# A change to a kernel

A Trainium2 kernel in Tile. Each change is traced through the code before it is run; then its result is given, and at the end why.

## The inputs

From the reference program:

~~~python
D_MODEL = 1024
BATCH = 1
SEQ = 512
DEPTH = 1
DEC_BATCH = 1
DEC_SEQ = 2048
PAST_LEN = 128
GRID_W = 64
D_MIX = D_MODEL
HEAD_DIM = 64
NA_HEADS = 4
NA_ROWS = 8
NA_COLS = 16
NA_WIDTH = NA_HEADS * HEAD_DIM
FN_GROUPS = 4
FN_GROUP_DIM = 64
FN_WIDTH = FN_GROUPS * FN_GROUP_DIM
MLA_HEADS = 4
MLA_Q_LORA = 256
MLA_KV_LORA = 128
MLA_NOPE = 64
MLA_ROPE = 32
MLA_V = 64
MLA_WIDTH = MLA_HEADS * MLA_V
MLA_Q_BLOCK = 128
ROPE_THETA = 10000.0
SGU_HEADS = 4
SGU_HEAD_DIM = 64
SGU_WIDTH = SGU_HEADS * SGU_HEAD_DIM
SGU_CHUNK = 128
D_IN = 3 * NA_WIDTH + FN_WIDTH + MLA_Q_LORA + MLA_KV_LORA + MLA_ROPE + 2 * SGU_WIDTH
D_FF = 2816
CONV_WIDTH = 3
ALPHA = (2 * DEPTH) ** 0.25
BETA = (8 * DEPTH) ** -0.25
LN_EPS = 1e-5
RMS_EPS = 1e-6
kernel_name = 'hymba_natten_fnet_mla_gmlp_encoder'
_drawn_inputs = setup_inputs
def setup_inputs(seed: int = 0) -> dict:
    key = jax.random.key(seed)
    ks = jax.random.split(key, 23)
    def nrm(k, shape, scale):
        return jax.random.normal(k, shape, jnp.float32) * scale
    L = DEPTH
    return {
        'x_prompt': nrm(ks[0], (BATCH, SEQ, D_MODEL), 1.0),
        'x_sample': nrm(ks[1], (DEC_BATCH, DEC_SEQ, D_MODEL), 1.0),
        'emb_ln_g': 1.0 + nrm(ks[2], (D_MODEL,), 0.05),
        'emb_ln_b': nrm(ks[3], (D_MODEL,), 0.02),
        'w_in': nrm(ks[4], (L, D_MODEL, D_IN), D_MODEL ** -0.5),
        'na_rpb': nrm(ks[5], (L, NA_HEADS, 2 * NA_ROWS - 1, 2 * NA_COLS - 1), 0.1),
        'mla_q_g': 1.0 + nrm(ks[6], (L, MLA_Q_LORA), 0.05),
        'w_uq': nrm(ks[7], (L, MLA_Q_LORA, MLA_HEADS, MLA_NOPE + MLA_ROPE), MLA_Q_LORA ** -0.5),
        'mla_kv_g': 1.0 + nrm(ks[8], (L, MLA_KV_LORA), 0.05),
        'w_ukv': nrm(ks[9], (L, MLA_KV_LORA, MLA_HEADS, MLA_NOPE + MLA_V), MLA_KV_LORA ** -0.5),
        'sgu_ln_g': 1.0 + nrm(ks[10], (L, SGU_WIDTH), 0.05),
        'sgu_ln_b': nrm(ks[11], (L, SGU_WIDTH), 0.02),
        'sgu_w': nrm(ks[12], (L, SGU_HEADS, SGU_CHUNK, SGU_CHUNK), SGU_CHUNK ** -0.5),
        'sgu_b': 1.0 + nrm(ks[13], (L, SGU_HEADS, SGU_CHUNK), 0.05),
        'w_out': nrm(ks[14], (L, D_MIX, D_MODEL), BETA * D_MIX ** -0.5),
        'ln1_g': 1.0 + nrm(ks[15], (L, D_MODEL), 0.05),
        'ln1_b': nrm(ks[16], (L, D_MODEL), 0.02),
        'w_up': nrm(ks[17], (L, D_MODEL, 2 * D_FF), D_MODEL ** -0.5),
        'conv_w': nrm(ks[18], (L, CONV_WIDTH, 2 * D_FF), 0.5),
        'conv_b': nrm(ks[19], (L, 2 * D_FF), 0.02),
        'w_down': nrm(ks[20], (L, D_FF, D_MODEL), BETA * D_FF ** -0.5),
        'ln2_g': 1.0 + nrm(ks[21], (L, D_MODEL), 0.05),
        'ln2_b': nrm(ks[22], (L, D_MODEL), 0.02),
    }
def setup_inputs(seed=0):
    import zlib
    import numpy as np
    out = dict(_drawn_inputs(seed))
    spreads = {}
    factors = {'emb_ln_b': 2.767,
     'na_rpb': 34.79,
     'mla_q_g': 8.0,
     'mla_kv_g': 8.0,
     'sgu_ln_g': 25.965,
     'sgu_ln_b': 45.545,
     'sgu_b': 18.979,
     'ln1_b': 2.792,
     'conv_b': 7.609,
     'ln2_b': 2.835}
    for name, (base, spread) in spreads.items():
        noise = np.random.default_rng([zlib.crc32(name.encode()), seed]).standard_normal(out[name].shape)
        drawn = base * np.exp(spread * noise) if base else spread * noise
        out[name] = __import__('jax').numpy.asarray(drawn.astype(out[name].dtype))
    for name, factor in factors.items():
        out[name] = (out[name] * factor).astype(out[name].dtype)
    return out
~~~

## The kernel

This version passes the check below. Parts that the changes do not touch are left out, as marked.

~~~python
import math
import numpy as np
import concourse.bass as bass
import concourse.tile as tile
from concourse import mybir
from concourse.masks import make_identity
F32 = mybir.dt.float32
F32R = mybir.dt.float32r
AF = mybir.ActivationFunctionType
ALU = mybir.AluOpType
AX = mybir.AxisListType
P = 128
D = 1024
KD = D // P
SEQS = ((0, 512), (1, 2048))
D_IN = 1952
D_FF = 2816
NF = D_FF // P
GRID_W = 64
ALPHA = 2.0 ** 0.25
LN_EPS = 1e-5
RMS_EPS = 1e-6
BIG = 1e30
RO = 5
RSZ = 800
NA_TYPES = {"A": (0, 384, 0), "B": (384, 512, -4), "C": (896, 384, -4), "P": (1280, 256, 0)}
NA_COLS = 1536
CW = (0, 8, 24, 32)
BLOCKS = ([(1, t) for t in range(5)], [(1, t) for t in range(5, 10)], [(1, t) for t in range(10, 15)],
          [(1, 15)] + [(0, t) for t in range(4)])
XW = 644
def shape_constants():
# ... lines 33 to 37 left out
    c["rope_c"] = np.tile(np.concatenate([cos.T, cos.T], axis=0), (4, 1))
    c["rope_s"] = np.tile(np.concatenate([-sin.T, sin.T], axis=0), (4, 1))
    def cs(a, b, n):
        k = (a * b) % n
        th = 2.0 * np.pi * k.astype(np.float64) / n
        return np.cos(th), np.sin(th)
    i64, i128 = np.arange(64), np.arange(128)
    C, S = cs(i64[:, None], i64[None, :], 64)
# ... lines 46 to 50 left out
    C, S = cs(i128[:, None], i128[None, :], 128)
    c["dft1"] = np.concatenate([C, -S, S, C], axis=1)
    for s, T in SEQS:
        B = T // P
        CB = P // B
        p = np.arange(P)
        C, S = cs((p % B)[:, None], i128[None, :], T)
        c[f"tw{s}"] = np.concatenate([C, C, S, -S], axis=1)
        C, S = cs(np.arange(B)[:, None], np.arange(B)[None, :], B)
# ... lines 60 to 68 left out
    for t, (q0, k0, rows) in {"A": (0, 0, 32), "B": (8, 4, 32), "C": (24, 20, 32), "P": (0, 0, 8)}.items():
# ... lines 70 to 81 left out
def bcast(ap, n):
    return bass.AP(ap.tensor, ap.offset, [list(ap.ap[0]), [0, n]] + [list(x) for x in ap.ap[1:]])
def rows(ap, n=P):
    return bass.AP(ap.tensor, ap.offset, [[0, n]] + [list(x) for x in ap.ap])
def weave(*gens):
    live = list(gens)
    while live:
        for g in list(live):
            if next(g, live) is live:
                live.remove(g)
class Builder:
    def __init__(self, tc, I, outs):
        self.tc, self.nc, self.I, self.outs = tc, tc.nc, I, outs
        self.uid = 0
    def t(self, pool, shape, tag, dt=F32, bufs=None):
        self.uid += 1
        kw = {} if bufs is None else {"bufs": bufs}
        return pool.tile(shape, dt, tag=tag, name=f"{tag}_{self.uid}", **kw)
    def load(self, out, in_):
        self.nc.sync.dma_start(out, in_)
    def store(self, out, in_):
        self.nc.sync.dma_start(out, in_)
    def hi(self, out, src, eng):
        nc = self.nc
        if eng == "act":
            nc.scalar.copy(out, src)
        elif eng == "dve":
            nc.vector.tensor_copy(out, src)
        else:
            nc.gpsimd.tensor_scalar(out, src, 1.0, 0.0, op0=ALU.mult, op1=ALU.add)
    def split(self, src, hi, lo, hi_eng="pool", lo_eng="pool"):
        nc = self.nc
        self.hi(hi, src, hi_eng)
        e = nc.gpsimd if lo_eng == "pool" else nc.vector
        e.tensor_tensor(lo, src, hi.bitcast(F32), op=ALU.subtract)
    def evac(self, ps, hi, lo):
        self.split(ps, hi, lo, "act", "dve")
    def mm3(self, ps, wh, wl, xh, xl, first, last):
        mm = self.nc.tensor.matmul
        mm(ps, wh, xh, start=first, stop=False)
        mm(ps, wh, xl, start=False, stop=False)
        mm(ps, wl, xh, start=False, stop=last)
    def rstd(self, small, out, var, eps, scale, tag):
        nc = self.nc
        s = self.t(small, list(out.shape), tag + "s")
        nc.scalar.activation(s, var, AF.Sqrt, bias=eps, scale=scale)
        nc.vector.reciprocal(out, s)
    def normalize(self, small, x, tag):
        nc = self.nc
        st = self.t(small, [P, 2, 6], tag + "st")
        for i in range(2):
            nc.vector.bn_stats(st[:, i], x[:, i * 512:(i + 1) * 512])
        mv = self.t(small, [P, 2], tag + "mv")
        nc.vector.bn_aggr(mv, st)
        r = self.t(small, [P, 1], tag + "r")
        self.rstd(small, r, mv[:, 1:2], self.eps_ln, 1.0, tag)
        nc.vector.tensor_scalar(x, x, mv[:, 0:1], r, op0=ALU.subtract, op1=ALU.mult)
    def affine(self, x, g, b, eng="pool"):
        e = self.nc.gpsimd if eng == "pool" else self.nc.vector
        e.tensor_tensor(x, x, g, op=ALU.mult)
        e.tensor_tensor(x, x, b, op=ALU.add)
    def build(self):
        tc, nc, I = self.tc, self.nc, self.I
        with tc.tile_pool(name="cst", bufs=1, reuse_waits="tile") as cst, tc.tile_pool(name="scr", bufs=1, space=bass.MemoryType.DRAM) as scr:
# ... lines 146 to 151 left out
            def const(v, tag):
                a = self.t(cst, [P, 1], tag)
                nc.vector.memset(a, v)
                return a
# ... lines 156 to 177 left out
            with tc.tile_pool(name="arena", bufs=1, reuse_waits="tile") as self.A:
                self.phase1()
                psum = tc.tile_pool(name="p2p", bufs=1, space=bass.MemoryType.PSUM, reuse_waits="tile")
                self.pp = pp = psum.__enter__()
                with tc.tile_pool(name="mps", bufs=2, reuse_waits="tile") as s1, \
                        tc.tile_pool(name="ffw", bufs=1, reuse_waits="tile") as w2, \
                        tc.tile_pool(name="ffs", bufs=2, reuse_waits="tile") as s2:
                    weave(self.mla_prep(s1), self.fourier(w2, s2))
                with tc.tile_pool(name="mls", bufs=2, reuse_waits="tile") as ms:
                    mla = self.mla(ms)
                    self.natten(mla)
                    wr = tc.tile_pool(name="wring", bufs=1, side="right", reuse_waits="tile")
                    self.wr = wr.__enter__()
                    pre = tc.tile_pool(name="pre", bufs=1, side="right", reuse_waits="tile")
# ... lines 192 to 194 left out
            with tc.tile_pool(name="p4x", bufs=1, reuse_waits="tile") as xp:
# ... lines 196 to 200 left out
            psum.__exit__(None, None, None)
    def a(self, i, shape, dt=F32):
        return self.t(self.A, shape, f"a{i}", dt)
    def phase1(self):
        tc, nc, I = self.tc, self.nc, self.I
        w_in = I["w_in"][0].rearrange("(k p) n -> p k n", p=P)
        with tc.tile_pool(name="p1w", bufs=1, reuse_waits="tile") as wp, tc.tile_pool(name="p1x", bufs=1, reuse_waits="tile") as xp, \
                tc.tile_pool(name="p1s", bufs=2, reuse_waits="tile") as sp, \
                tc.tile_pool(name="p1p", bufs=1, space=bass.MemoryType.PSUM, reuse_waits="tile") as pp:
# ... lines 210 to 215 left out
            def load_w(i):
                f, c0, n = min(i, 13), max(i - 13, 0) * P, 32 if i == 15 else P
                s0 = src_off[i]
                raw = self.t(xp, [P, KD, P], "uv", bufs=2)
                self.load(raw[:, :, :n], w_in[:, :, s0:s0 + n])
                self.split(raw[:, :, :n], wh[f][:, :, c0:c0 + n], wl[f][:, :, c0:c0 + n], "act", "dve" if i < 4 or i % 2 else "pool")
# ... lines 222 to 225 left out
            def sgu_consts():
                self.load(sg, rows(I["sgu_ln_g"][0]))
                self.load(sb, rows(I["sgu_ln_b"][0]))
                for h in range(4):
                    self.load(bsb[64 * (h % 2):64 * (h % 2) + 64, h // 2], rows(I["sgu_b"][0, h], 64))
                wraw = self.t(xp, [P, 4, P], "uv", bufs=2)
                self.load(wraw, I["sgu_w"][0].rearrange("h p q -> p h q"))
                ps = self.t(pp, [P, 4, P], "tr", bufs=2)
                for h in range(4):
                    nc.tensor.transpose(ps[:, h], wraw[:, h], self.ident)
                nc.scalar.copy(wsT, ps)
            def conv_consts():
                raw = self.t(xp, [2 * NF, 4, P], "uv", bufs=2)
                for i in range(3):
                    self.load(raw[:, i], I["conv_w"][0, i].rearrange("(f p) -> f p", p=P))
                self.load(raw[:, 3], I["conv_b"][0].rearrange("(f p) -> f p", p=P))
                ps = self.t(pp, [P, 4, 2 * NF], "tr", bufs=2)
                for i in range(4):
                    nc.tensor.transpose(ps[:, i], raw[:, i], self.ident[:2 * NF, :2 * NF])
                nc.scalar.copy(self.cc, ps)
# ... lines 246 to 262 left out
            def turn(b):
                xh, xl = [], []
                for k in range(KD):
                    ps = self.t(pp, [P, 512], "tr", bufs=2)
                    for t in range(4):
                        nc.tensor.transpose(ps[:, t * P:(t + 1) * P], xs[b][t][:, k * P:(k + 1) * P], self.ident)
                    xh.append(self.t(xp, [P, 512], "xTh", F32R, bufs=9))
                    xl.append(self.t(xp, [P, 512], "xTl", F32R, bufs=9))
                    self.evac(ps, xh[k], xl[k])
                xT[b] = xh, xl
# ... lines 273 to 361 left out
    def mla_prep(self, sp):
        tc, nc, I, pp = self.tc, self.nc, self.I, self.pp
# ... lines 364 to 366 left out
        def scaled(raw, g, hi, lo):
            nc.gpsimd.tensor_scalar(hi, raw, g, 0.0, op0=ALU.mult, op1=ALU.add)
            nc.vector.scalar_tensor_tensor(lo, raw, g, hi.bitcast(F32), op0=ALU.mult, op1=ALU.subtract)
        uq = I["w_uq"][0].rearrange("(k p) h e -> p k h e", p=P)
        wraw = self.a(11, [P, 3, 512])
        raw = wraw[:, 0:2]
# ... lines 373 to 392 left out
        for s, T in SEQS:
            for b in range(T // 512):
# ... lines 395 to 424 left out
                def qproj(m):
                    ps = self.t(pp, [P, 512], "s", bufs=3)
                    for k in range(2):
                        sl = slice(m * P, (m + 1) * P)
                        self.mm3(ps, uqh[:, k, sl], uql[:, k, sl], ch[:, k], cl[:, k], k == 0, k == 1)
                    return ps
# ... lines 431 to 463 left out
                nc.gpsimd.tensor_tensor(kro[:, :, 0:16], x1, cb, op=ALU.mult)
                nc.gpsimd.tensor_tensor(tmp[:, :, 0:16], x2, sn, op=ALU.mult)
                nc.gpsimd.tensor_tensor(kro[:, :, 16:32], x1, sn, op=ALU.mult)
                nc.gpsimd.tensor_tensor(tmp[:, :, 16:32], x2, cb, op=ALU.mult)
                nc.gpsimd.tensor_tensor(kro[:, :, 0:16], kro[:, :, 0:16], tmp[:, :, 0:16], op=ALU.subtract)
                nc.gpsimd.tensor_tensor(kro[:, :, 16:32], kro[:, :, 16:32], tmp[:, :, 16:32], op=ALU.add)
                ps = self.t(pp, [P, 512], "t", bufs=3)
                for t in range(4):
                    nc.tensor.transpose(ps[0:32, t * P:(t + 1) * P], kro[:, t], self.ident)
                q = self.t(sp, [P, 512], "q", bufs=3)
                nc.scalar.copy(q[0:32], ps[0:32])
                self.store(self.Kr[s][:, tsl], q[0:32])
                yield
    def natten(self, nxt):
        with self.tc.tile_pool(name="naw", bufs=1, reuse_waits="tile") as wp, self.tc.tile_pool(name="nas", bufs=2, reuse_waits="tile") as sp:
            self.natten_body(wp, sp, nxt)
    def natten_body(self, wp, sp, ahead):
        nc, I, pp = self.nc, self.I, self.pp
        rt = self.t(wp, [4, RSZ // 32, 32], "rt")
        nc.vector.memset(rt, 0.0)
        self.load(rt[:, RO:RO + 15, 0:31], I["na_rpb"][0])
        nc.vector.tensor_scalar(rt, rt, -1.0, None, op0=ALU.mult)
        self.store(self.R, rt.rearrange("h a b -> h (a b)"))
        zero = self.t(wp, [P, 512], "zero", F32R)
        nc.vector.memset(zero.bitcast(F32), 0.0)
        grid = lambda a: a.rearrange("p (r c) -> p r c", c=GRID_W)
        na_mask = I["na_mask"].rearrange("p (a b) -> p a b", a=3)
        CFG = [dict(T=512, nr=8, types="P", ch0=(0,), lo=1280, n=256, ilo=(0, 0), nrep=(1, 1)),
# ... lines 492 to 495 left out
        def raw(s, j, i):
            a = self.a((3, 4)[cnt["raw"] % 2], [P, CFG[s]["T"]])
            cnt["raw"] += 1
            self.load(a, self.z[s][2 * i + j])
            return a
        def prologue_qk(s, j, eng):
            T, nrt = CFG[s]["T"], len(CFG[s]["types"])
            qraw, kraw = raw(s, j, 0), raw(s, j, 1)
            ix = ((11, 12, 0, 1), (2, 5, 6, 7))[j]
            qh, ql = [self.a(x, [P, nrt, 4, P], F32R) for x in ix[:2]]
            kh, kl = [self.a(x, [P, T], F32R) for x in ix[2:]]
            for i in range(nrt):
                src = qraw.rearrange("p (i r c q) -> p i c r q", r=8, c=4, q=16)[:, i]
                dh, dl = [a[:, i].rearrange("p c (r q) -> p c r q", q=16)[:, :, ::-1, ::-1] for a in (qh, ql)]
                self.split(src, dh, dl, "act", "dve" if s == 0 or j == 0 else "pool")
            self.split(kraw, kh, kl, "act", eng)
            st["qk", s, j] = (qh, ql, kh, kl)
            st["v", s, j] = raw(s, j, 2)
        def prologue_v(s, j, c):
# ... lines 515 to 522 left out
            for k0 in range(0, nch, 4):
                n = min(4, nch - k0)
                ps = self.t(pp, [P, 4, 2, 64], "t", bufs=3)
                for k in range(n):
                    kk = k0 + k
                    nc.tensor.transpose(ps[:, k].rearrange("p h d -> p (h d)"), vc[:, kk * P:(kk + 1) * P], self.ident)
                ksl = slice(k0, k0 + n)
                nc.scalar.copy(vr[:, ksl, :, 0], ps[:, :n])
                nc.vector.tensor_tensor(vr[:, ksl, :, 1], ps[:, :n], vp[:, ksl, :, 0], op=ALU.subtract)
            st["vr", s, j, c] = vr
        def table(s, j, c, hh):
            C = CFG[s]
# ... lines 535 to 544 left out
            for ty in sorted(set(C["types"])):
                off, n, ro = NA_TYPES[ty]
                a0 = h * RSZ + (RO + ro) * 32 - 8 * ct
                self.load(tbl[:, off - lo_c:off - lo_c + n],
                          bass.AP(self.R.tensor, self.R.offset + a0, [[32, 8], [1, 16], [1, n]]))
            (nc.gpsimd if s else nc.vector).tensor_tensor(tbl, tbl, st["mask"], op=ALU.add)
            st["tbl", s, h, ct] = tbl
        def scores(u):
            s, j, c, hh, i = u
            C = CFG[s]
            h, ct = 2 * j + hh, (0, 1, 1, 2)[c]
            hs = slice(64 * hh, 64 * hh + 64)
            qh, ql, kh, kl = st["qk", s, j]
            off, n, _ = NA_TYPES[C["types"][i]]
            off -= C["lo"]
            c0 = C["ch0"][i]
            ps = self.t(pp, [P, 512], "s", bufs=3)
            ksl = [grid(a)[hs, 4 * c0:4 * c0 + n // 32, CW[c]:CW[c] + 32] for a in (kh, kl)]
            self.mm3(ps[:, :n], qh[hs, i, c], ql[hs, i, c], ksl[0], ksl[1], True, True)
            E = self.t(sp, [P, 512], "E", bufs=5)
            m = self.t(sp, [P, 1], "nam", bufs=6)
            nc.vector.tensor_tensor_reduce(E[:, :n], ps[:, :n], st["tbl", s, h, ct][:, off:off + n], 1.0, self.high,
                                           op0=ALU.add, op1=ALU.min, accum_out=m)
            sm = self.t(sp, [P, 1], "nasm", bufs=6)
            nc.scalar.activation(E[:, :n], E[:, :n], AF.Exp, bias=m, scale=-1.0, accum_out=sm)
            r = self.t(sp, [P, 1], "nar", bufs=6)
            nc.vector.reciprocal(r, sm)
            nc.gpsimd.tensor_scalar(E[:, :n], E[:, :n], r, 0.0, op0=ALU.mult, op1=ALU.add)
            st["E", u] = E
        def flip(u):
            s, j, c, hh, i = u
            C = CFG[s]
# ... lines 577 to 581 left out
            E = st.pop(("E", u))
# ... lines 583 to 589 left out
        def values(s, j, c, hh):
            C = CFG[s]
            nrt, nch = len(C["types"]), C["nr"] // 4
            ph, pl = st.pop(("p", s, j, c, hh))
            vr = st["vr", s, j, c]
            v = lambda k: vr[:, k, hh].rearrange("p a d -> p (a d)")
            po = self.t(pp, [P, 512], "o", bufs=2)
            if nrt > 1:
                nc.tensor.matmul(po, v(0), zero, start=True, stop=False)
            for k in range(nch):
                w = C["nrep"][k] * P
                a0 = k * 256 + C["ilo"][k] * P
                osl = po[:, C["ilo"][k] * P:C["ilo"][k] * P + w]
                nc.tensor.matmul(osl, v(k), ph[:, a0:a0 + w], start=k == 0 and nrt == 1, stop=False)
                nc.tensor.matmul(osl, v(k), pl[:, a0:a0 + w], start=False, stop=k == nch - 1)
            if c == 0 and hh == 0:
                st["oT"] = self.t(sp, [P, C["T"]], "oT", bufs=1)
            nn = nrt * P
            hs, ho = slice(64 * hh, 64 * hh + 64), slice(64 - 64 * hh, 128 - 64 * hh)
            hb = self.t(sp, [P, 512], "hb", bufs=1)
            nc.scalar.copy(hb[hs, :nn], po[ho, :nn])
            dst = st["oT"].rearrange("p (r c q) -> p r c q", c=4, q=16)[hs, :, c]
            nc.vector.tensor_tensor(dst, po[hs, :nn].rearrange("p (r q) -> p r q", q=16),
                                    hb[hs, :nn].rearrange("p (r q) -> p r q", q=16), op=ALU.add)
            if c == 3 and hh == 1:
                self.store(self.mix[s][P * j:P * j + P], st["oT"])
        groups = [(s, j, c, hh) for s in range(2) for j in range(2) for c in range(4) for hh in range(2)]
        LAG = 3
        pend = []
        units = [g + (i,) for g in groups for i in range(len(CFG[g[0]]["types"]))]
        prologue_qk(0, 0, "dve")
        prologue_v(0, 0, 0)
        table(0, 0, 0, 0)
        for x in range(len(units) + LAG + 1):
            if x < len(units):
                u = units[x]
                s, j, c, hh, i = u
                if i == 0:
                    gi = groups.index(u[:4])
                    nxt = groups[gi + 1] if gi + 1 < len(groups) else None
                    if nxt:
                        if nxt[3] == 0 and nxt[2] > 0:
                            prologue_v(*nxt[:3])
                        if nxt[2] == 0 and nxt[3] == 0:
                            prologue_v(*nxt[:3])
                        table(*nxt)
                    if c == 1 and hh == 0 and (s, j) != (1, 1):
                        nj = (0, 1) if (s, j) == (0, 0) else (1, 0) if (s, j) == (0, 1) else (1, 1)
                        st["want"] = nj
                    if c == 3 and hh == 0 and (s, j) != (1, 1):
                        prologue_qk(*st["want"], "pool")
                scores(u)
                if x == len(units) - 12:
                    next(ahead)
            if pend and pend[0][0] <= x:
                values(*pend.pop(0)[1])
            y = x - LAG
            if 0 <= y < len(units):
                flip(units[y])
                s, j, c, hh, i = units[y]
                if i == len(CFG[s]["types"]) - 1:
                    pend.append((x + 1, (s, j, c, hh)))
        for p in pend:
            values(*p[1])
    def fourier(self, wp, sp):
        tc, nc, I, pp = self.tc, self.nc, self.I, self.pp
        def table(name, n):
            raw = self.t(wp, [P, n], "raw_" + name[:4])
            self.load(raw, I[name])
            hi = self.t(wp, [P, n], "h_" + name, F32R)
            lo = self.t(wp, [P, n], "l_" + name, F32R)
            self.split(raw, hi, lo)
            return hi, lo
        d0 = table("dft0", 256)
        d1 = table("dft1", 512)
        d2 = [table(f"dft2{s}", 256) for s, _ in SEQS]
        for s, T in SEQS:
            B = T // P
            CB = P // B
            tw = self.t(wp, [P, 512], "tw", bufs=2)
            self.load(tw, I[f"tw{s}"])
            for j in range(2):
# ... lines 672 to 675 left out
                for i in range(0, T, 512):
                    self.split(f[:, i:i + 512], fh[:, i:i + 512], fl[:, i:i + 512], "act", "pool")
                zh = self.t(sp, [P, 256, B], "zh", F32R, bufs=1)
                zl = self.t(sp, [P, 256, B], "zl", F32R, bufs=1)
                fv = [a.rearrange("p (t b) -> p t b", b=B) for a in (fh, fl)]
                for b in range(0, B, 2):
                    ps = self.t(pp, [P, 2, 256], "s", bufs=3)
                    for i in range(2):
                        lh, ll = fv[0][:, :, b + i], fv[1][:, :, b + i]
                        nc.tensor.matmul(ps[:, i], lh, d0[0], start=True, stop=False)
                        nc.tensor.matmul(ps[:, i], lh, d0[1], start=False, stop=False)
                        nc.tensor.matmul(ps[:, i], ll, d0[0], start=False, stop=True)
                    oh, ol = [a[:, :, b:b + 2].rearrange("p x t -> p t x") for a in (zh, zl)]
                    self.evac(ps, oh, ol)
                zv = [a.rearrange("p (g r c) b -> p g r (c b)", g=2, r=2) for a in (zh, zl)]
                nct = 64 // CB
                for q4 in range(2 * nct // 4):
                    Yh = self.t(sp, [P, 4, 2, P], "Yh", F32R)
                    Yl = self.t(sp, [P, 4, 2, P], "Yl", F32R)
                    for q2 in range(2):
                        ps = self.t(pp, [P, 2, 2, P], "t", bufs=3)
                        for q in range(2):
                            x = q4 * 4 + q2 * 2 + q
                            g, ct = x // nct, x % nct
                            o = ps[:, q].rearrange("p r k -> p (r k)")
                            for ri in range(2):
                                zsl = [a[:, g, ri, ct * P:(ct + 1) * P] for a in zv]
                                dsl = [a[:, ri * 256:(ri + 1) * 256] for a in d1]
                                self.mm3(o, zsl[0], zsl[1], dsl[0], dsl[1], ri == 0, ri == 1)
                        A = self.t(sp, [P, 2, 2, P], "A", bufs=2)
                        Bm = self.t(sp, [P, 2, 2, P], "Bm", bufs=2)
                        ta = tw[:, 0:256].rearrange("p (r k) -> p r k", r=2)
                        tb = tw[:, 256:512].rearrange("p (r k) -> p r k", r=2)
                        nc.vector.tensor_tensor(A, ps, bcast(ta, 2), op=ALU.mult)
                        nc.vector.tensor_tensor(Bm, ps[:, :, ::-1], bcast(tb, 2), op=ALU.mult)
                        (nc.gpsimd if s == 1 and j == 1 else nc.vector).tensor_tensor(A, A, Bm, op=ALU.add)
                        qs = slice(2 * q2, 2 * q2 + 2)
                        nc.scalar.copy(Yh[:, qs], A)
                        nc.vector.tensor_tensor(Yl[:, qs], A, Yh[:, qs].bitcast(F32), op=ALU.subtract)
                    po = self.t(pp, [P, 4, P], "o", bufs=2)
                    for ri in range(2):
                        dsl = [a[:, ri * P:(ri + 1) * P] for a in d2[s]]
                        self.mm3(po, dsl[0], dsl[1], Yh[:, :, ri], Yl[:, :, ri], ri == 0, ri == 1)
                    ob = self.t(sp, [P, 4, P], "ob")
                    nc.scalar.copy(ob, po)
                    m = self.mix[s]
                    x0 = j * 2 * nct + q4 * 4
                    self.store(bass.AP(m.tensor, m.offset + (256 + x0 * CB) * T, [[P, P], [CB * T, 4], [1, P]]), ob)
                    yield
    def mla(self, sp):
        nc, pp = self.nc, self.pp
        QG = 256
        units = [(s, h, g, q) for s, T in SEQS[::-1] for h in range(4) for g in range(T // QG) for q in range(2)]
        K, V, Q, E, PT, PO = {}, {}, {}, {}, {}, {}
        nk = lambda s: SEQS[s][1] // 512
        cnt = {"K": 0, "V": 0, "E": 0, "PT": 0}
        ring = {"K": (11, 12, 0), "V": (1, 9), "E": (3, 4, 8), "PT": (10, 2, 5, 6, 7)}
        def slot(name, shape, dt):
            r = ring[name]
            i = r[cnt[name] % len(r)]
            cnt[name] += 1
            return self.a(i, shape, dt)
        def load_k(s, h, c):
            csl = slice(c * 512, c * 512 + 512)
            raw = self.t(sp, [P, 512], "raw", bufs=3)
            self.load(raw[0:64], self.K[s][h // 2, 64 * (h % 2):64 * (h % 2) + 64, csl])
            self.load(raw[64:96], self.Kr[s][:, csl])
            if c % 2 == 0:
                K[s, h] = K.get((s, h), []) + [slot("K", [96, 2, min(2, nk(s)), 512], F32R)]
            k = K[s, h][c // 2][:, :, c % 2]
            self.split(raw[0:96], k[:, 0], k[:, 1], "act", "dve" if h == 0 else "pool")
            K[s, h, c] = k
        def load_v(s, h):
            n = nk(s)
            v = slot("V", [P, 4 * n, 2, 64], F32R)
            for c in range(n):
                raw = self.t(sp, [P, 4, 64], "raw", bufs=3)
                self.load(raw, self.V[s][c * 512:c * 512 + 512, 64 * h:64 * h + 64].rearrange("(t p) e -> p t e", p=P))
                t4 = slice(4 * c, 4 * c + 4)
                self.split(raw, v[:, t4, 0], v[:, t4, 1], "act", "pool")
            V[s, h] = v
        def load_q(s, h, g):
            gsl = slice(g * QG, g * QG + QG)
            raw = self.t(sp, [P, QG], "raw", bufs=3)
            self.load(raw[0:64], self.Q[s][h // 2, 64 * (h % 2):64 * (h % 2) + 64, gsl])
            self.load(raw[64:96], self.Q[s][2, 32 * h:32 * h + 32, gsl])
            q = self.t(sp, [96, 2, QG], "Q", F32R, bufs=3)
            self.split(raw[0:96], q[:, 0], q[:, 1])
            Q[s, h, g] = q
        def scores(u, c):
            s, h, g, q = u
            if c == 0:
                E[u] = (slot("E", [P, 512 * nk(s)], F32), self.t(sp, [P, nk(s)], "m4", bufs=3))
            e, m4 = E[u]
            qsl = slice(q * P, (q + 1) * P)
            qt, kt = Q[s, h, g], K[s, h, c]
            ps = self.t(pp, [P, 512], "s", bufs=3)
            self.mm3(ps, qt[:, 0, qsl], qt[:, 1, qsl], kt[:, 0], kt[:, 1], True, True)
            nc.vector.tensor_scalar(e[:, c * 512:c * 512 + 512], ps, 1.0, self.low, op0=ALU.mult, op1=ALU.max,
                                    accum_out=m4[:, c:c + 1])
        def softmax(u):
            s, h, g, q = u
            e, m = E[u]
            rq = self.rq[s][:, g * (QG // P) + q:g * (QG // P) + q + 1]
            if nk(s) > 1:
                m = self.t(sp, [P, 1], "mm", bufs=3)
                nc.vector.tensor_reduce(m, E[u][1], axis=AX.X, op=ALU.max)
            nm = self.t(sp, [P, 1], "mnm", bufs=3)
            nc.vector.tensor_scalar(nm, m, rq, -1.0, op0=ALU.mult, op1=ALU.mult)
            sm = self.t(sp, [P, 1], "msm", bufs=3)
            nc.scalar.activation(e, e, AF.Exp, bias=nm, scale=rq, accum_out=sm)
            r = self.t(sp, [P, 1], "mrc", bufs=3)
            nc.vector.reciprocal(r, sm)
            nc.gpsimd.tensor_scalar(e, e, r, 0.0, op0=ALU.mult, op1=ALU.add)
        def turn(u, c):
            s, h, g, q = u
            if q == 0:
                pt2 = slot("PT", [P, 2, 4, QG], F32R)
                PT[s, h, g, c] = [pt2[:, 0], pt2[:, 1]]
            e = E[u][0]
            ph, pl = [x[:, :, q * P:(q + 1) * P] for x in PT[s, h, g, c]]
            pt = self.t(pp, [P, 4, P], "t", bufs=3)
            for k in range(4):
                kk = c * 4 + k
                nc.tensor.transpose(pt[:, k], e[:, kk * P:(kk + 1) * P], self.ident)
            if c == 0 and nk(s) > 1 and q == 0:
                pf = self.t(sp, [P, 4, P], "pf", bufs=1)
                nc.scalar.copy(pf, pt)
                self.split(pf, ph, pl)
            else:
                self.evac(pt, ph, pl)
        def values(grp, c):
            s, h, g = grp
            n = nk(s)
            if c == 0:
                PO[grp] = self.t(pp, [P, QG], "o", bufs=2)
            ph, pl = PT.pop((s, h, g, c))
            for k in range(4):
                v = V[s, h][:, 4 * c + k].rearrange("p a d -> p (a d)")
                nc.tensor.matmul(PO[grp], v, ph[:, k], start=c == 0 and k == 0, stop=False)
                nc.tensor.matmul(PO[grp], v, pl[:, k], start=False, stop=c == n - 1 and k == 3)
        def finish(grp):
            s, h, g = grp
            po = PO.pop(grp)
            hb = self.t(sp, [64, QG], "mhb", bufs=1)
            nc.scalar.copy(hb, po[64:128])
            o = self.t(sp, [64, QG], "om", bufs=1)
            nc.vector.tensor_tensor(o, po[0:64], hb, op=ALU.add)
            self.store(self.mix[s][512 + 64 * h:512 + 64 * h + 64, g * QG:g * QG + QG], o)
        LAG = 2
        N = len(units)
        seen = set()
        def once(f, *a):
            if (f, a) not in seen:
                seen.add((f, a))
                f(*a)
        for c in range(4):
# ... lines 833 to 836 left out
        for x in range(N + LAG + 1):
            a = units[x] if x < N else None
            b = units[x - LAG] if 0 <= x - LAG < N else None
            p = units[x - LAG - 1][:3] if x > LAG and x - LAG <= N and units[x - LAG - 1][3] == 1 else None
            if a:
                s, h, g, q = a
                for c in range(nk(s)):
                    once(load_k, s, h, c)
                once(load_q, s, h, g)
                if q == 1:
                    n = units[x + 1] if x + 1 < N else None
                    if n:
                        once(load_q, *n[:3])
                if (g, q) == (0, 1):
                    once(load_v, s, h)
                    n = (s, h + 1) if h < 3 else (s - 1, 0)
                    if n[0] >= 0:
                        for c in range(min(2, nk(n[0]))):
                            once(load_k, *n, c)
                if s == 1 and h == 2 and (g, q) == (0, 0):
                    self.load_wout()
            for c in range(4):
                if a and c < nk(a[0]):
                    scores(a, c)
                if b and c < nk(b[0]):
                    turn(b, c)
                if p and c < nk(p[0]):
                    values(p, c)
            if a:
                softmax(a)
            if p:
                finish(p)
            yield
    def wtile(self):
        return self.t(self.wr, [P, KD, P], "w", F32R, bufs=16)
    def wload(self, src, hi_eng="act", lo_eng="pool"):
        raw = self.t(self.wr, [P, KD, P], "wraw", bufs=2)
        self.load(raw, src)
        hi, lo = self.wtile(), self.wtile()
        self.split(raw, hi, lo, hi_eng, lo_eng)
        return hi, lo
    def load_wout(self):
        wo = self.I["w_out"][0].rearrange("(k p) (a n) -> p k a n", p=P, a=KD)
        self.wout = [self.wload(wo[:, k], "act", "pool") for k in range(KD)]
    def outproj(self, xp):
        tc, nc, I, pp = self.tc, self.nc, self.I, self.pp
        flat = lambda a: a.rearrange("p k n -> p (k n)")
        with tc.tile_pool(name="p3", bufs=2, reuse_waits="tile") as sp:
            g_bc = self.t(sp, [P, D], "ln1g", bufs=1)
            b_bc = self.t(sp, [P, D], "ln1b", bufs=1)
            self.load(g_bc, rows(I["ln1_g"][0]))
            self.load(b_bc, rows(I["ln1_b"][0]))
            wout = self.wout
            for s, T in SEQS[::-1]:
                mix = self.mix[s].rearrange("(k p) t -> p k t", p=P)
                for t in range(T // P):
                    tl = slice(t * P, (t + 1) * P)
                    early = s == 1 and t < 1
                    raw = self.t(self.wr, [P, KD, P], "wraw", bufs=2) if early else self.t(sp, [P, KD, P], "mraw", bufs=2)
                    self.load(raw, mix[:, :, tl])
                    mh, ml = [self.t(self.pre if early else sp, [P, KD, P], x, F32R) for x in ("mh", "ml")]
                    self.split(raw, mh, ml, "act", "dve")
                    if (s, t) in BLOCKS[0]:
                        x = self.t(xp, [P, D], "acc", bufs=10)
                        self.x2sb[s, t] = x
                    else:
                        x = self.t(sp, [P, D], "x", bufs=2)
                    self.load(x, self.y1[s][tl])
                    for nn in range(2):
                        ps = self.t(pp, [P, 512], "t", bufs=3)
                        nsl = slice(nn * 512, nn * 512 + 512)
                        for k in range(KD):
                            a, b = [flat(w)[:, nsl] for w in wout[k]]
                            nc.tensor.matmul(ps, mh[:, k], a, start=k == 0, stop=False)
                            nc.tensor.matmul(ps, mh[:, k], b, start=False, stop=False)
                            nc.tensor.matmul(ps, ml[:, k], a, start=False, stop=k == KD - 1)
                        nc.vector.scalar_tensor_tensor(x[:, nsl], x[:, nsl], ALPHA, ps, op0=ALU.mult, op1=ALU.add)
                    self.normalize(sp, x, "ln1")
                    self.affine(x, g_bc, b_bc)
                    self.store(self.x2[s][tl], x)
                    if (s, t) == BLOCKS[1][1]:
                        self.prologue(xp, 0)
    def ffn_consts(self, xp):
        self.x2sb, self.ready = {}, {}
        xh = self.t(xp, [P, KD, XW], "xh", F32R)
        xl = self.t(xp, [P, KD, XW], "xl", F32R)
        self.fc = (xh, xl)
    def prologue(self, xp, bi):
        nc, pp = self.nc, self.pp
        xh, xl = self.fc
        def edge(c, s, row):
            if row < 0 or row >= SEQS[s][1]:
                for x in (xh, xl):
                    nc.gpsimd.memset(x[:, :, c:c + 1].bitcast(F32), 0.0)
                return
            e = self.t(xp, [P, KD, 1], "edge", bufs=2)
            nc.sync.dma_start(e[:, :, 0], self.x2[s][row].rearrange("(k p) -> p k", p=P), allow_slow_non_contiguous=True)
            self.split(e, xh[:, :, c:c + 1], xl[:, :, c:c + 1])
        tiles = BLOCKS[bi]
        col, acc = {}, {}
        c = 0
        for i, (s, t) in enumerate(tiles):
            if i == 0 or tiles[i - 1][0] != s:
                edge(c, s, t * P - 1)
                c += 1
            x = self.x2sb.get((s, t))
            if x is None:
                x = self.t(xp, [P, D], "acc", bufs=10)
                self.load(x, self.x2[s][t * P:(t + 1) * P])
            acc[s, t] = x
            col[s, t] = c
            for k4 in range(2):
                ps = self.t(pp, [P, 4, P], "o", bufs=2)
                for k in range(4):
                    kk = k4 * 4 + k
                    nc.tensor.transpose(ps[:, k], x[:, kk * P:(kk + 1) * P], self.ident)
                sl = (slice(None), slice(k4 * 4, k4 * 4 + 4), slice(c, c + P))
                self.evac(ps, xh[sl], xl[sl])
            c += P
        s, t = tiles[-1]
        edge(c, s, (t + 1) * P)
        c += 1
        w = c + c % 2
        if w > c:
            edge(c, 0, -1)
        self.ready[bi] = (col, acc, c - 2, w)
    def ffn(self, xp):
        nc, I, pp = self.nc, self.I, self.pp
        flat = lambda a: a.rearrange("p k n -> p (k n)")
        wup = I["w_up"][0].rearrange("(k p) n -> p k n", p=P)
        wdn = I["w_down"][0].rearrange("(f p) (a n) -> p f a n", p=P, a=KD)
        xh, xl = self.fc
        cw, cb = self.cc, self.cc[:, 3]
        def epilogue(st, x, last, i):
            s, t = st
            self.normalize(sp, x, "ln2")
            nc.gpsimd.tensor_tensor(x, x, g_bc, op=ALU.mult)
            nc.vector.tensor_tensor(x, x, b_bc, op=ALU.add)
            self.store(self.outs[s][0, t * P:(t + 1) * P], x)
        sp_cm = self.tc.tile_pool(name="p4s", bufs=2, reuse_waits="tile")
        sp = sp_cm.__enter__()
        g_bc = self.t(sp, [P, D], "ln2g", bufs=1)
        b_bc = self.t(sp, [P, D], "ln2b", bufs=1)
        self.load(g_bc, rows(I["ln2_g"][0]))
        self.load(b_bc, rows(I["ln2_b"][0]))
        groups = [list(range(f, f + 2)) for f in range(0, 18, 2)] + [list(range(18, 22))]
        for bi, tiles in enumerate(BLOCKS):
            last = bi == len(BLOCKS) - 1
            col, acc, n, w = self.ready[bi]
            half = (w // 2 + 1) // 2 * 2
            chunks = [(0, half), (half, w - half)]
            for fs in groups:
                gs = []
                for f in fs:
                    cc = []
                    for part in range(2):
# ... lines 993 to 995 left out
                        for c0, cn in chunks:
                            ps = self.t(pp, [P, 512], "s", bufs=3)
                            for k in range(KD):
                                self.mm3(ps[:, :cn], uh[:, k], ul[:, k], xh[:, k, c0:c0 + cn], xl[:, k, c0:c0 + cn], k == 0, k == KD - 1)
                            nc.scalar.copy(hb[:, c0:c0 + cn], ps[:, :cn])
                        c = self.t(sp, [P, XW], f"c{part}")
                        nc.vector.tensor_scalar(c[:, :n], hb[:, 0:n], cw[:, 0, ft:ft + 1], cb[:, ft:ft + 1], op0=ALU.mult, op1=ALU.add)
                        nc.vector.scalar_tensor_tensor(c[:, :n], hb[:, 1:n + 1], cw[:, 1, ft:ft + 1], c[:, :n], op0=ALU.mult, op1=ALU.add)
                        nc.vector.scalar_tensor_tensor(c[:, :n], hb[:, 2:n + 2], cw[:, 2, ft:ft + 1], c[:, :n], op0=ALU.mult, op1=ALU.add)
                        cc.append(c)
                    nc.scalar.activation(cc[0][:, :n], cc[0][:, :n], AF.Gelu_apprx_tanh)
                    nc.vector.tensor_tensor(cc[0][:, :n], cc[0][:, :n], cc[1][:, :n], op=ALU.mult)
                    gh = self.t(sp, [P, XW], "gh", F32R, bufs=5)
                    gl = self.t(sp, [P, XW], "gl", F32R, bufs=5)
                    nc.scalar.copy(gh[:, :n], cc[0][:, :n])
                    nc.vector.tensor_tensor(gl[:, :n], cc[0][:, :n], gh[:, :n].bitcast(F32), op=ALU.subtract)
                    dh, dl = self.wload(wdn[:, f])
                    gs.append((gh, gl, flat(dh), flat(dl)))
                if fs is groups[-1] and not last:
                    self.prologue(xp, bi + 1)
                for st in tiles:
                    o = col[st] - 1
                    x = acc[st]
                    tl = slice(o, o + P)
                    for nn in range(2):
                        nsl = slice(nn * 512, nn * 512 + 512)
                        ps = self.t(pp, [P, 512], "t", bufs=3)
                        for a, (gh, gl, dh, dl) in enumerate(gs):
                            nc.tensor.matmul(ps, gh[:, tl], dh[:, nsl], start=a == 0, stop=False)
                            nc.tensor.matmul(ps, gh[:, tl], dl[:, nsl], start=False, stop=False)
                            nc.tensor.matmul(ps, gl[:, tl], dh[:, nsl], start=False, stop=a == len(gs) - 1)
                        if fs[0] == 0:
                            nc.vector.scalar_tensor_tensor(x[:, nsl], x[:, nsl], ALPHA, ps, op0=ALU.mult, op1=ALU.add)
                        else:
                            nc.vector.tensor_tensor(x[:, nsl], x[:, nsl], ps, op=ALU.add)
            for i, st in enumerate(tiles):
                epilogue(st, acc[st], last, i)
        sp_cm.__exit__(None, None, None)
_INS = ['x_prompt', 'x_sample', 'emb_ln_g', 'emb_ln_b', 'w_in', 'na_rpb', 'mla_q_g', 'w_uq', 'mla_kv_g', 'w_ukv',
        'sgu_ln_g', 'sgu_ln_b', 'sgu_w', 'sgu_b', 'w_out', 'ln1_g', 'ln1_b', 'w_up', 'conv_w', 'conv_b', 'w_down',
        'ln2_g', 'ln2_b']
_OUTS = [((1, 512, 1024), 'float32'), ((1, 2048, 1024), 'float32')]
def kernel(**inputs):
    import concourse.bacc as _bacc
    from concourse.bass_utils import run_bass_kernel_spmd as _run
    nc = _bacc.Bacc("TRN2", target_bir_lowering=False, num_devices=1)
    arrays, I, outs = {}, {}, []
    host = {name: np.ascontiguousarray(inputs[name]) for name in _INS}
    host.update(shape_constants())
    for name, a in host.items():
        arrays[f"in_{name}_dram"] = a
        I[name] = nc.dram_tensor(f"in_{name}_dram", a.shape, mybir.dt.from_np(a.dtype), kind="ExternalInput").ap()
    for i, (shape, dtype) in enumerate(_OUTS):
        outs.append(nc.dram_tensor(f"out_{i}_dram", shape, mybir.dt.from_np(np.dtype(dtype)), kind="ExternalOutput").ap())
    with tile.TileContext(nc, schedule_with_timeline_sim=True) as tc:
        Builder(tc, I, outs).build()
    r = _run(nc, [arrays], core_ids=[0])
    return tuple(r.results[0][f"out_{i}_dram"] for i in range(len(_OUTS)))
~~~

## The check

Each version is built for the chip and then run in the instruction-level simulator with its race detector on. The run must end, and the outputs must be finite and agree with the reference within bounds. A version can fail by a data race, a semaphore race, a deadlock, NaN or inf, wrong values, a read of memory that it has not written, or a refusal by the build. The simulator fills memory that was never written with NaN and refuses most reads of bytes that still belong to an earlier tile. Tile gives a tile its slot at its first write; tiles of one tag take their slots in the order in which the code first writes them, while other ready work may be reordered; a deadlock over slots is found when the kernel is built.

## Change 1, to the kernel above

~~~diff
--- before.py
+++ after.py
@@ -729,9 +729,10 @@
         K, V, Q, E, PT, PO = {}, {}, {}, {}, {}, {}
         nk = lambda s: SEQS[s][1] // 512
         cnt = {"K": 0, "V": 0, "E": 0, "PT": 0}
-        ring = {"K": (11, 12, 0), "V": (1, 9), "E": (3, 4, 8), "PT": (10, 2, 5, 6, 7)}
-        def slot(name, shape, dt):
-            r = ring[name]
+        rings = ({"K": (0, 1), "V": (9, 8), "E": (3, 4), "PT": (2, 5, 6, 7)},
+                 {"K": (11, 12, 0), "V": (1, 9), "E": (3, 4, 8), "PT": (10, 2, 5, 6, 7)})
+        def slot(s, name, shape, dt):
+            r = rings[s][name]
             i = r[cnt[name] % len(r)]
             cnt[name] += 1
             return self.a(i, shape, dt)
@@ -741,13 +742,13 @@
             self.load(raw[0:64], self.K[s][h // 2, 64 * (h % 2):64 * (h % 2) + 64, csl])
             self.load(raw[64:96], self.Kr[s][:, csl])
             if c % 2 == 0:
-                K[s, h] = K.get((s, h), []) + [slot("K", [96, 2, min(2, nk(s)), 512], F32R)]
+                K[s, h] = K.get((s, h), []) + [slot(s, "K", [96, 2, min(2, nk(s)), 512], F32R)]
             k = K[s, h][c // 2][:, :, c % 2]
             self.split(raw[0:96], k[:, 0], k[:, 1], "act", "dve" if h == 0 else "pool")
             K[s, h, c] = k
         def load_v(s, h):
             n = nk(s)
-            v = slot("V", [P, 4 * n, 2, 64], F32R)
+            v = slot(s, "V", [P, 4 * n, 2, 64], F32R)
             for c in range(n):
                 raw = self.t(sp, [P, 4, 64], "raw", bufs=3)
                 self.load(raw, self.V[s][c * 512:c * 512 + 512, 64 * h:64 * h + 64].rearrange("(t p) e -> p t e", p=P))
@@ -765,7 +766,7 @@
         def scores(u, c):
             s, h, g, q = u
             if c == 0:
-                E[u] = (slot("E", [P, 512 * nk(s)], F32), self.t(sp, [P, nk(s)], "m4", bufs=3))
+                E[u] = (slot(s, "E", [P, 512 * nk(s)], F32), self.t(sp, [P, nk(s)], "m4", bufs=3))
             e, m4 = E[u]
             qsl = slice(q * P, (q + 1) * P)
             qt, kt = Q[s, h, g], K[s, h, c]
@@ -790,7 +791,7 @@
         def turn(u, c):
             s, h, g, q = u
             if q == 0:
-                pt2 = slot("PT", [P, 2, 4, QG], F32R)
+                pt2 = slot(s, "PT", [P, 2, 4, QG], F32R)
                 PT[s, h, g, c] = [pt2[:, 0], pt2[:, 1]]
             e = E[u][0]
             ph, pl = [x[:, :, q * P:(q + 1) * P] for x in PT[s, h, g, c]]
@@ -882,40 +883,52 @@
         tc, nc, I, pp = self.tc, self.nc, self.I, self.pp
         flat = lambda a: a.rearrange("p k n -> p (k n)")
         with tc.tile_pool(name="p3", bufs=2, reuse_waits="tile") as sp:
+            wout = self.wout
+            order = [(s, t) for s, T in SEQS[::-1] for t in range(T // P)]
+            got = {}
+            def fetch(i):
+                s, t = order[i]
+                tl = slice(t * P, (t + 1) * P)
+                raw = self.t(sp, [P, KD, P], "mraw", bufs=2) if i else self.t(self.wr, [P, KD, P], "wraw", bufs=2)
+                self.load(raw, self.mix[s].rearrange("(k p) t -> p k t", p=P)[:, :, tl])
+                mh, ml = [self.t(sp if i else self.pre, [P, KD, P], x, F32R) for x in ("mh", "ml")]
+                self.split(raw, mh, ml, "act", "dve")
+                got[i] = mh, ml
+            def project(i):
+                s, t = order[i]
+                tl = slice(t * P, (t + 1) * P)
+                mh, ml = got.pop(i)
+                if (s, t) in BLOCKS[0]:
+                    x = self.t(xp, [P, D], "acc", bufs=10)
+                    self.x2sb[s, t] = x
+                else:
+                    x = self.t(sp, [P, D], "x", bufs=2)
+                self.load(x, self.y1[s][tl])
+                if i == 0:
+                    self.load(g_bc, rows(I["ln1_g"][0]))
+                    self.load(b_bc, rows(I["ln1_b"][0]))
+                for nn in range(2):
+                    ps = self.t(pp, [P, 512], "t", bufs=3)
+                    nsl = slice(nn * 512, nn * 512 + 512)
+                    for k in range(KD):
+                        a, b = [flat(w)[:, nsl] for w in wout[k]]
+                        nc.tensor.matmul(ps, mh[:, k], a, start=k == 0, stop=False)
+                        nc.tensor.matmul(ps, mh[:, k], b, start=False, stop=False)
+                        nc.tensor.matmul(ps, ml[:, k], a, start=False, stop=k == KD - 1)
+                    nc.vector.scalar_tensor_tensor(x[:, nsl], x[:, nsl], ALPHA, ps, op0=ALU.mult, op1=ALU.add)
+                self.normalize(sp, x, "ln1")
+                self.affine(x, g_bc, b_bc)
+                self.store(self.x2[s][tl], x)
+            fetch(0)
+            fetch(1)
             g_bc = self.t(sp, [P, D], "ln1g", bufs=1)
             b_bc = self.t(sp, [P, D], "ln1b", bufs=1)
-            self.load(g_bc, rows(I["ln1_g"][0]))
-            self.load(b_bc, rows(I["ln1_b"][0]))
-            wout = self.wout
-            for s, T in SEQS[::-1]:
-                mix = self.mix[s].rearrange("(k p) t -> p k t", p=P)
-                for t in range(T // P):
-                    tl = slice(t * P, (t + 1) * P)
-                    early = s == 1 and t < 1
-                    raw = self.t(self.wr, [P, KD, P], "wraw", bufs=2) if early else self.t(sp, [P, KD, P], "mraw", bufs=2)
-                    self.load(raw, mix[:, :, tl])
-                    mh, ml = [self.t(self.pre if early else sp, [P, KD, P], x, F32R) for x in ("mh", "ml")]
-                    self.split(raw, mh, ml, "act", "dve")
-                    if (s, t) in BLOCKS[0]:
-                        x = self.t(xp, [P, D], "acc", bufs=10)
-                        self.x2sb[s, t] = x
-                    else:
-                        x = self.t(sp, [P, D], "x", bufs=2)
-                    self.load(x, self.y1[s][tl])
-                    for nn in range(2):
-                        ps = self.t(pp, [P, 512], "t", bufs=3)
-                        nsl = slice(nn * 512, nn * 512 + 512)
-                        for k in range(KD):
-                            a, b = [flat(w)[:, nsl] for w in wout[k]]
-                            nc.tensor.matmul(ps, mh[:, k], a, start=k == 0, stop=False)
-                            nc.tensor.matmul(ps, mh[:, k], b, start=False, stop=False)
-                            nc.tensor.matmul(ps, ml[:, k], a, start=False, stop=k == KD - 1)
-                        nc.vector.scalar_tensor_tensor(x[:, nsl], x[:, nsl], ALPHA, ps, op0=ALU.mult, op1=ALU.add)
-                    self.normalize(sp, x, "ln1")
-                    self.affine(x, g_bc, b_bc)
-                    self.store(self.x2[s][tl], x)
-                    if (s, t) == BLOCKS[1][1]:
-                        self.prologue(xp, 0)
+            for i in range(len(order)):
+                if i + 2 < len(order):
+                    fetch(i + 2)
+                project(i)
+                if order[i] == BLOCKS[1][1]:
+                    self.prologue(xp, 0)
     def ffn_consts(self, xp):
         self.x2sb, self.ready = {}, {}
         xh = self.t(xp, [P, KD, XW], "xh", F32R)
~~~

### Trace

1. The diff, in order.
 - `ring` becomes `rings`, one per sequence. Sequence 1 keeps its arena tags. Sequence 0 gets K (0,1), V (9,8), E (3,4), PT (2,5,6,7). `cnt` stays shared.
 - `load_k`, `load_v`, `scores` and `turn` pass `s` to `slot`. The shapes are unchanged.
 - `outproj` is split into `fetch` (mraw/wraw, mh, ml) and `project` (acc or x, PSUM tag `t`, norm, store). It fetches two tiles ahead, and the ln1 loads move into `project(0)`.

2. Names and calls. All four calls of `slot` in the printed lines carry `s`. Lines 833 to 836 of `mla` are left out. They are unchanged by the diff, and a direct call to `slot` there would show as a hunk only if edited. `g_bc` and `b_bc` are read inside `project` as closure variables and assigned before the loop calls `project(0)`. `fetch(0)` and `fetch(1)`, called earlier, do not use them.

3. Sizes. Sequence 0's K is [96,2,1,512], 4 KiB. V is [P,4,2,64], 2 KiB. E is [P,512], 2 KiB. PT is [P,2,4,256], 8 KiB. PT uses tags that already hold PT in sequence 1. K goes to a1, which holds sequence 1's V at 16*2*64*4 = 8 KiB. V goes to a8, which holds sequence 1's E at 8 KiB. No tag grows. In `outproj` the tags, shapes and bufs stay the same, so no space is added.

4. K at the changeover. Sequence 1 makes 8 K tiles: a11,a12 / a0,a11 / a12,a0 / a11,a12. Count 8, for (0,0), is prefetched during (1,3) and takes a0. Its last holder was the second K tile of (1,2), whose scores are finished in the code. Count 9, at x=65, takes a1, last held by V[1,2]. Count 10, at x=69, takes a0, whose K[0,0] was last read by scores at x=67. Count 11, at x=73, takes a1 after K[0,1] ended at x=71. K closes.

5. V at the changeover. V[1,3] has count 3 and sits in a9. V[0,0] has count 4, and 4 % 2 = 0 gives `(9, 8)[0]`, again a9. `load_v(0,0)` is written at x=65, while unit 63's group is still to be read by `values` at x = 63+3 = 66. Can the new tile overwrite live data? No: these are separate tiles of one tag with bufs=1, so the first write waits for all readers of V[1,3]. Can that wait close a cycle? The values at x=66 need V[1,3], the PT tiles of (1,3,7) and an `o` bank, and none of these comes from V[0,0]. The blocked item is the split. Its `raw` buffer is one of three, and work at x=66 for group (1,3,7) uses no `raw`. This is a stall and not a cycle.

6. Later V. V[0,1] takes a8 at x=69. E[62] was there and was turned at x=64. V[0,2] takes a9 at x=73, after the values of V[0,0] at x=70. V[0,3] takes a8 at x=77, after x=74. These close.

7. E at the changeover. Unit 63 has count 63, 63 % 3 = 0, so a3. Unit 64 has 64 % 2 = 0, so a3 too. `scores(64)` at x=64 is written before `turn(63)` at x=65. The vector instruction that fills E[64] waits for the transposes of E[63]. Those need only the finished softmax of 63, PT tiles allocated at x=64 and a `t` bank. Unit 65 takes a4, whose holder 61 was turned at x=63.

8. E in the steady state. With a ring of two and LAG = 2, `scores(66, 0)` writes a3 before `turn(64, 0)` reads it out, in the same trip. Is this a deadlock at build? The chain is E[66] first write -> transposes of 64 -> softmax(64) -> E[64]. The transposes write `t` banks (3), while blocked scores hold `s` banks (3). Even if scores 66, 67 and 68 fill all three `s` banks, `turn(64)` needs none of them. m4, mnm and msm are first written in code order, and no earlier unit waits on a later one. The slot is taken at the first write and other ready work may pass it, so the transposes and their evacuations can be placed first. This costs overlap but forms no cycle.

9. PT at the changeover. Sequence 1 makes 128 tiles. Group (1,3,7) has counts 124 to 127: a7, a10, a2, a5. Group (0,0,0) has count 128, 128 % 4 = 0, so a2. `turn(64,0)` at x=66 is written before `values((1,3,7), 2)`, which reads a2. The evacuation of `pt` waits for that matmul. The matmul needs PT data from turns 62 and 63, V[1,3] and PO. The transposes for 62 and 63 precede unit 64's in the `t` tag, so unit 64's bank cannot starve them. Count 129, at x=68, takes a5, last read at x=66. Counts 130 and 131 take a6 and a7, both free. Count 132 at x=74 returns to a2, whose group (0,0,0) was read at x=68.

10. Joint cycle. The waits of steps 5, 7, 8 and 9 combine as: V[0,0] -> values at x=66 -> turn(63) -> softmax(63); E[64] -> turn(63); PT 128 -> values at x=66; E[66] -> turn(64). The transposes of turn(64) do not need PT 128, only its evacuation does. Every arrow ends in a unit of sequence 1, and none of these arrows makes a unit of sequence 1 wait on sequence 0.

11. `outproj` tags. `fetch(0)` uses wr and pre, as `early` did. `fetch(1)` and `fetch(2)` fill the two mh/ml buffers of `sp`, and `project(0)` reads pre. At i=1 `fetch(3)` is written before `project(1)`, but it needs the buffer of fetch 1. `project(1)` needs mh 1, wout, x and a `t` bank, with nothing from fetch 3, so the split of 3 falls behind project 1's matmuls. mraw: fetch 3 reuses the buffer of 1 after split 1. Fetch 5 reuses 3's after split 3, which waits for `project(1)`. x has two buffers or acc. A middle trip, i=9: fetch 11 waits on project 9. The last trips, i=18 and 19, fetch nothing. No wait points from a project to a later fetch.

12. Could a FIFO choice of buffers break this? For `w` with bufs=16, the four-f group of the passing code makes 24 tiles with 8 held to the end, so a free buffer is taken rather than a fixed turn. In `outproj` both views give the same answer.

13. Contents. `order` runs 16 tiles of sequence 1, then 4 of sequence 0, as before. `got.pop(i)` returns the right pair. The columns `tl` match in fetch and project. `prologue(xp, 0)` comes after index 6, (1,6). Block 0 holds tiles 0 to 4, and its edge row 640 is in tile 5, stored at i=5. The gains are loaded before the first `affine`.

14. Hardware. No operand changes engine or memory. Per the Trainium skill's PSUM page an accumulation group must begin with a clearing matmul, unless it shares a bank x quadrant with an earlier group that cleared it and uses other columns, or the region is set to 0 first and no matmul clears. Each `ps` keeps `start=k == 0` with its own tile, and nn=0 and nn=1 use different tiles. Moving the ln1 loads adds no unsynchronised reader, since they are ordinary tile writes read by `affine`.

15. Weighing. The riskiest accesses are the writes to a3, a9 and a2 before their old readers appear in the code, with fetch 3 beside them. They are closed by `e = E[u][0]`, `V[s, h]`, `PT.pop((s, h, g, c))` and `got.pop(i)`, which read only older tiles, so the waits are acyclic. What remains is the builder's handling of such inversions, a deadlock risk. The forecast is a pass.

Verdict before the run: it passes the check (chance of passing: 77 in 100).

### Result

The version passed the check.

## Why change 1 passed

A near version read memory that it had not written, or went out of bounds:

~~~text
RuntimeError: Attempt to read data for sbuf tensor ln1g_3008_13605 (id: 1936) accessed memory that's potentially conflicting with
  - a10_2818_12939 (line 99, 
~~~

From that version to this one:

~~~diff
--- before.py
+++ after.py
@@ -885,39 +885,49 @@
         with tc.tile_pool(name="p3", bufs=2, reuse_waits="tile") as sp:
             wout = self.wout
-            for s, T in SEQS[::-1]:
-                mix = self.mix[s].rearrange("(k p) t -> p k t", p=P)
-                for t in range(T // P):
-                    tl = slice(t * P, (t + 1) * P)
-                    early = s == 1 and t < 1
-                    raw = self.t(self.wr, [P, KD, P], "wraw", bufs=2) if early else self.t(sp, [P, KD, P], "mraw", bufs=2)
-                    self.load(raw, mix[:, :, tl])
-                    mh, ml = [self.t(self.pre if early else sp, [P, KD, P], x, F32R) for x in ("mh", "ml")]
-                    self.split(raw, mh, ml, "act", "dve")
-                    if (s, t) in BLOCKS[0]:
-                        x = self.t(xp, [P, D], "acc", bufs=10)
-                        self.x2sb[s, t] = x
-                    else:
-                        x = self.t(sp, [P, D], "x", bufs=2)
-                    self.load(x, self.y1[s][tl])
-                    if early:
-                        g_bc = self.t(sp, [P, D], "ln1g", bufs=1)
-                        b_bc = self.t(sp, [P, D], "ln1b", bufs=1)
-                    elif (s, t) == (1, 1):
-                        self.load(g_bc, rows(I["ln1_g"][0]))
-                        self.load(b_bc, rows(I["ln1_b"][0]))
-                    for nn in range(2):
-                        ps = self.t(pp, [P, 512], "t", bufs=3)
-                        nsl = slice(nn * 512, nn * 512 + 512)
-                        for k in range(KD):
-                            a, b = [flat(w)[:, nsl] for w in wout[k]]
-                            nc.tensor.matmul(ps, mh[:, k], a, start=k == 0, stop=False)
-                            nc.tensor.matmul(ps, mh[:, k], b, start=False, stop=False)
-                            nc.tensor.matmul(ps, ml[:, k], a, start=False, stop=k == KD - 1)
-                        nc.vector.scalar_tensor_tensor(x[:, nsl], x[:, nsl], ALPHA, ps, op0=ALU.mult, op1=ALU.add)
-                    self.normalize(sp, x, "ln1")
-                    self.affine(x, g_bc, b_bc)
-                    self.store(self.x2[s][tl], x)
-                    if (s, t) == BLOCKS[1][1]:
-                        self.prologue(xp, 0)
+            order = [(s, t) for s, T in SEQS[::-1] for t in range(T // P)]
+            got = {}
+            def fetch(i):
+                s, t = order[i]
+                tl = slice(t * P, (t + 1) * P)
+                raw = self.t(sp, [P, KD, P], "mraw", bufs=2) if i else self.t(self.wr, [P, KD, P], "wraw", bufs=2)
+                self.load(raw, self.mix[s].rearrange("(k p) t -> p k t", p=P)[:, :, tl])
+                mh, ml = [self.t(sp if i else self.pre, [P, KD, P], x, F32R) for x in ("mh", "ml")]
+                self.split(raw, mh, ml, "act", "dve")
+                got[i] = mh, ml
+            def project(i):
+                s, t = order[i]
+                tl = slice(t * P, (t + 1) * P)
+                mh, ml = got.pop(i)
+                if (s, t) in BLOCKS[0]:
+                    x = self.t(xp, [P, D], "acc", bufs=10)
+                    self.x2sb[s, t] = x
+                else:
+                    x = self.t(sp, [P, D], "x", bufs=2)
+                self.load(x, self.y1[s][tl])
+                if i == 0:
+                    self.load(g_bc, rows(I["ln1_g"][0]))
+                    self.load(b_bc, rows(I["ln1_b"][0]))
+                for nn in range(2):
+                    ps = self.t(pp, [P, 512], "t", bufs=3)
+                    nsl = slice(nn * 512, nn * 512 + 512)
+                    for k in range(KD):
+                        a, b = [flat(w)[:, nsl] for w in wout[k]]
+                        nc.tensor.matmul(ps, mh[:, k], a, start=k == 0, stop=False)
+                        nc.tensor.matmul(ps, mh[:, k], b, start=False, stop=False)
+                        nc.tensor.matmul(ps, ml[:, k], a, start=False, stop=k == KD - 1)
+                    nc.vector.scalar_tensor_tensor(x[:, nsl], x[:, nsl], ALPHA, ps, op0=ALU.mult, op1=ALU.add)
+                self.normalize(sp, x, "ln1")
+                self.affine(x, g_bc, b_bc)
+                self.store(self.x2[s][tl], x)
+            fetch(0)
+            fetch(1)
+            g_bc = self.t(sp, [P, D], "ln1g", bufs=1)
+            b_bc = self.t(sp, [P, D], "ln1b", bufs=1)
+            for i in range(len(order)):
+                if i + 2 < len(order):
+                    fetch(i + 2)
+                project(i)
+                if order[i] == BLOCKS[1][1]:
+                    self.prologue(xp, 0)
     def ffn_consts(self, xp):
         self.x2sb, self.ready = {}, {}
~~~

The fragile place is the first read of `g_bc` and `b_bc`, in `self.affine(x, g_bc, b_bc)` for tile (1,0). The line that keeps it right is `if i == 0:` in `project`, with both `self.load` calls under it. They are written before that `affine`, so Tile orders the reads after the loads. `fetch(0)` and `fetch(1)`, called before the tiles are declared, use neither.

The near version declares both tiles under `if early:`, which is trip (1,0), but loads them under `elif (s, t) == (1, 1):`. Trip (1,0) therefore runs `affine` on tiles without a write. The message names a read of `ln1g_3008_13605` against `a10_2818_12939`, so those bytes conflict with an arena tile. The deciding rule is in the check's text and the message: most reads of memory that is unwritten or still another tile's are refused, as this read of `ln1g` was.

The fetch order also holds. `fetch(3)` is written before `project(1)` and needs the mh/ml buffers of fetch 1, but `project(1)` takes nothing from fetch 3. In `mla`, `scores(66, 0)` reuses a3 before `turn(64, 0)` is written. That turn needs only the older unit's softmax, a `t` bank and PT tiles, so the waits have no cycle.

On a chip. No chip run of this version is shown, and a pass in the simulator leaves that open.

The trace in hindsight. The forecast was right. Step 13 decided the point that the near version breaks: "The gains are loaded before the first `affine`". Steps 5 to 9 and 11 closed the slot inversions; the recounted arena tags, counts and trips agree with the code. Step 10 is false where it says "Every arrow ends in a unit of sequence 1": its own arrow E[66] -> turn(64) ends in unit 64, which is the first unit of sequence 0, since sequence 1 has units 0 to 63. The arrow still points to an older unit, so no cycle follows. Step 12's 24 `w` tiles rest partly on left-out up-projection lines. The pass settles step 15's doubt about deadlock in this build.

To carry over. When constant loads are moved into a loop or a helper to run later, find the first trip that reads the tile and check that the load is written before the read.
